# A change to a kernel

A Trainium2 kernel in Tile. Each change is traced through the code before it is run; then its result is given, and at the end why.

## The inputs

From the reference program:

~~~python
D_MODEL = 1024
BATCH = 1
SEQ = 512
DEPTH = 1
HEAD_DIM = 64
ROPE_THETA = 500000.0
ROT_DIM = HEAD_DIM // 4
Q_BLOCK = 128
NEG_INF = -1e30
DIFF_HEADS = 4
DIFF_QK_DIM = HEAD_DIM
DIFF_V_DIM = 2 * HEAD_DIM
MLA_HEADS = 8
MLA_Q_RANK = 384
MLA_KV_RANK = 256
MLA_NOPE_DIM = 64
MLA_ROPE_DIM = 32
MLA_V_DIM = 64
DIL_PATTERNS = ((128, 1), (512, 4), (2048, 16))
DIL_GROUPS = len(DIL_PATTERNS)
DIL_HEADS = 4
DIL_QK_DIM = HEAD_DIM
DIL_V_DIM = 2 * HEAD_DIM
BRANCH_A = DIFF_HEADS * DIFF_V_DIM
BRANCH_B = MLA_HEADS * MLA_V_DIM
BRANCH_C = DIL_HEADS * DIL_V_DIM
N_BRANCHES = 3
IN_SIZES = (DIFF_HEADS * 2 * DIFF_QK_DIM, DIFF_HEADS * 2 * DIFF_QK_DIM, DIFF_HEADS * DIFF_V_DIM,
            MLA_Q_RANK, MLA_KV_RANK, MLA_ROPE_DIM,
            DIL_GROUPS * DIL_HEADS * DIL_QK_DIM, DIL_GROUPS * DIL_HEADS * DIL_QK_DIM,
            DIL_GROUPS * DIL_HEADS * DIL_V_DIM,
            N_BRANCHES * D_MODEL)
IN_WIDTH = int(sum(IN_SIZES))
N_EXPERTS = 16
TOP_K = 2
~~~

The reference program's inputs, by name, type and shape:

~~~text
x: float32 [1, 512, 1024]
positions: int32 [1, 512]
ln_in_g: float32 [1024]
ln_in_b: float32 [1024]
w_in: float32 [1, 1024, 8352]
b_gate: float32 [1, 3072]
lam_q1: float32 [1, 64]
lam_k1: float32 [1, 64]
lam_q2: float32 [1, 64]
lam_k2: float32 [1, 64]
diff_norm_g: float32 [1, 128]
mla_q_norm_g: float32 [1, 384]
mla_kv_norm_g: float32 [1, 256]
w_mla_qb: float32 [1, 384, 768]
w_mla_kvb: float32 [1, 256, 1024]
w_branch_a: float32 [1, 512, 1024]
w_branch_b: float32 [1, 512, 1024]
w_branch_c: float32 [1, 512, 1024]
w_out: float32 [1, 1024, 1024]
ln1_g: float32 [1, 1024]
ln1_b: float32 [1, 1024]
router_w: float32 [1024, 16]
router_bias: float32 [16]
w_exp_gate: float32 [1, 16, 1024, 256]
w_exp_up: float32 [1, 16, 1024, 256]
w_exp_down: float32 [1, 16, 256, 1024]
w_sh_gate: float32 [1, 1024, 256]
w_sh_up: float32 [1, 1024, 256]
w_sh_down: float32 [1, 256, 1024]
ln2_g: float32 [1, 1024]
ln2_b: float32 [1, 1024]
~~~

## The kernel

This version passes the check below. Parts that the changes do not touch are left out, as marked.

~~~python
import itertools
import math
from contextlib import ExitStack
import concourse.bass as bass
import concourse.tile as tile
from concourse import mybir
from concourse._compat import with_exitstack
import concourse._compat as _compat
def _warn_once_fixed(msg, *args, **kwargs):
    pass
_compat.warn_once_per_call_stack = _warn_once_fixed
_compat.log.warn_once_per_call_stack = _warn_once_fixed
# ... lines 13 to 19 left out
BF = mybir.dt.bfloat16
I32 = mybir.dt.int32
AF = mybir.ActivationFunctionType
OP = mybir.AluOpType
AX = mybir.AxisListType
PSUM = bass.MemoryType.PSUM
DRAM = bass.MemoryType.DRAM
D = 1024
S = 512
NT = 4
KB = 8
NE = 16
NL = 3
CAP = 128
ALPHA = 2.0 ** 0.25
LAM_INIT = 0.8 - 0.6 * math.exp(-0.0)
WCH = 2048
NEG = -1e30
THETA = 500000.0
# ... lines 39 to 45 stand in the diff
    def __getattr__(self, name):
        return lambda *a, **k: self.ops.append(lambda: getattr(self.engine, name)(*a, **k))
class Body:
    def __init__(self, ctx, tc, a, stop=None, dbg=None, cap=CAP):
        self.ctx, self.tc, self.nc, self.a = ctx, tc, tc.nc, a
        self.stop, self.dbg, self.cap = stop, dbg or {}, cap
        self.alt = 0
# ... lines 53 to 62 left out
    def recip_sqrt_steps(self, pool, v, eps, n):
# ... lines 64 to 67 left out
        nc.vector.tensor_scalar(ve, v, float(eps), None, op0=OP.add)
# ... lines 69 to 76 left out
        nc.vector.scalar_tensor_tensor(y, t, 1.5, y, op0=OP.add, op1=OP.mult)
# ... lines 78 to 84 left out
    def slot_tile(self, kind):
        n = self.wn[kind]
        self.wn[kind] = (n + 1) % sum(b[kind] for _, *b in self.wps)
        for pool, *b in self.wps:
            if n < b[kind]:
                return pool.tile([128, self.wlen], FR if kind in (1, 2) else F32, name=f"w{kind}", bufs=b[kind])
            n -= b[kind]
    def wpools(self, wlen, *pools):
        self.wlen, self.wps, self.wn = wlen, list(pools), [0, 0, 0, 0]
    def wstart(self, src, n, kind=0):
        raw = self.slot_tile(kind)
        self.nc.sync.dma_start(raw[:, :n], src)
        return raw
    def wsplit(self, raw, n, steps=1, eng=None):
        hi, lo = self.slot_tile(1), self.slot_tile(2)
        for i in range(0, n, n // steps):
            cs = slice(i, i + n // steps)
            self.split(hi[:, cs], lo[:, cs], raw[:, cs], eng)
# ... lines 103 to 105 left out
    def split(self, hi, lo, src, eng=None):
        nc = self.nc
        nc.scalar.activation(hi, src, AF.Copy)
        (eng or nc.vector).tensor_sub(lo, src, hi.bitcast(F32))
    def evac(self, out, src):
        self.alt ^= 1
        if self.alt:
            self.nc.scalar.activation(out, src, AF.Copy)
        else:
            self.nc.vector.tensor_copy(out, src)
    def mm_bank(self):
        return self.ps.tile([128, 512], F32, name="mm", bufs=2)
    def tr_bank(self):
        return self.ps.tile([128, 512], F32, name="tr", bufs=2)
    def sc_bank(self):
        return self.ps.tile([128, 512], F32, name="sc", bufs=2)
    def pv_bank(self):
        return self.ps.tile([128, 512], F32, name="pv", bufs=1)
    def consts(self):
        nc, tc, ctx = self.nc, self.tc, self.ctx
        cp = self.cp = ctx.enter_context(tc.tile_pool(name="consts", bufs=1))
# ... lines 127 to 129 left out
        self.ps = ctx.enter_context(tc.tile_pool(name="psum", bufs=1, space=PSUM))
# ... lines 131 to 134 left out
        nc.gpsimd.dma_start(self.inv, self.a["inv_freq"].to_broadcast([128, 24]))
        self.jp = cp.tile([128, 128], I32, name="jp")
        nc.gpsimd.iota(self.jp, pattern=[[1, 128]], base=0, channel_multiplier=-1)
        self.idf = cp.tile([128, 128], F32, name="idf")
        nc.vector.tensor_scalar(self.idf, self.jp, 0.0, None, op0=OP.is_equal)
        self.idr = cp.tile([128, 128], FR, name="idr")
        nc.vector.tensor_scalar(self.idr, self.jp, 0.0, None, op0=OP.is_equal)
    def rope_tables(self):
# ... lines 143 to 152 left out
        v.tensor_tensor(f["ang"], posf[:, :, None].to_broadcast(sh), inv[:, None, :].to_broadcast(sh), op=OP.mult)
        def rnd(out, src, scale):
            v.tensor_scalar(out, src, scale, None, op0=OP.mult)
            v.tensor_scalar(out, out, 12582912.0, None, op0=OP.add)
            v.tensor_scalar(out, out, -12582912.0, None, op0=OP.add)
# ... lines 158 to 177 left out
        v.tensor_scalar(f["t"], f["t"], -1.0, math.pi / 2, op0=OP.mult, op1=OP.add)
# ... lines 179 to 181 left out
    def masks(self):
        nc, cp = self.nc, self.cp
        dm = self.jp
        mk = cp.tile([128, 9, 128], BF, name="mk")
# ... lines 186 to 204 left out
    def vectors(self):
# ... lines 206 to 217 left out
        nc.gpsimd.dma_start(lam, a["lam"].to_broadcast([128, 256]))
# ... lines 219 to 221 left out
        nc.vector.reduce_sum(sm, pr, axis=AX.X)
# ... lines 223 to 225 left out
        nc.vector.tensor_scalar(self.nlam, self.nlam, -LAM_INIT, None, op0=OP.add)
# ... lines 227 to 230 left out
    def ln_norm(self, pool, x, gb):
        nc = self.nc
        st = pool.tile([128, 2, 6], F32, name="ln_st", bufs=2)
        for i in range(2):
            nc.vector.bn_stats(st[:, i, :], x[:, i * 512:(i + 1) * 512])
        mv = pool.tile([128, 2], F32, name="ln_mv", bufs=2)
        nc.vector.bn_aggr(mv, st)
# ... lines 238 to 240 left out
        nc.scalar.activation(x, x, AF.Identity, scale=rs, bias=nm)
        nc.vector.tensor_mul(x, x, gb[:, 0])
        nc.gpsimd.tensor_add(x, x, gb[:, 1])
    def to_T(self, x, c, hi, lo):
        nc = self.nc
        for g in range(2):
            p = self.tr_bank()
            for k in range(4):
                kb = 4 * g + k
                nc.tensor.transpose(p[:, k * 128:(k + 1) * 128], x[:, kb * 128:(kb + 1) * 128], self.idf)
# ... lines 251 to 253 left out
    def ln_in(self):
        nc, tc, a = self.nc, self.tc, self.a
        self.xctx = ExitStack()
        xp = self.xctx.enter_context(tc.tile_pool(name="xnT", bufs=1, side="right", reuse_waits="tile"))
# ... lines 258 to 261 left out
        self.xn_dram = self.dp.tile([NT, 128, D], F32, name="xn_dram")
        with tc.tile_pool(name="ln0", bufs=1) as lp:
            xs = []
            xin = a["x"].rearrange("(i c) d -> c i d", c=NT)
            for c in range(NT):
                xt = lp.tile([128, D], F32, name="x_in", bufs=NT)
                nc.sync.dma_start(xt, xin[c])
                xs.append(xt)
            gb = lp.tile([128, 2, D], F32, name="gb")
            nc.sync.dma_start(gb, a["ln_in"].to_broadcast([128, 2 * D]))
# ... lines 272 to 276 left out
    def proj(self, src, ncols, use):
# ... lines 278 to 280 left out
        for c2 in range(2):
            p = self.mm_bank().rearrange("p (c n) -> p c n", c=2)
# ... lines 283 to 289 left out
    def rope(self, q, nh, off, half, coff):
        g = self.nc.gpsimd
        sh = [128, NT, nh, half]
        cs = self.cos[:, :, None, coff:coff + half].to_broadcast(sh)
        sn = self.sin[:, :, None, coff:coff + half].to_broadcast(sh)
        x1 = q[:, :, :, off:off + half]
        x2 = q[:, :, :, off + half:off + 2 * half]
        t = [self.qp.tile([128, 128], F32, name=f"rt{i}", bufs=1)[:, :NT * nh * half]
             .rearrange("p (c h d) -> p c h d", c=NT, h=nh) for i in range(4)]
        g.tensor_tensor(t[0], x1, cs, op=OP.mult)
        g.tensor_tensor(t[1], x2, sn, op=OP.mult)
        g.tensor_tensor(t[2], x2, cs, op=OP.mult)
        g.tensor_tensor(t[3], x1, sn, op=OP.mult)
        g.tensor_tensor(x1, t[0], t[1], op=OP.subtract)
# ... lines 304 to 395 left out
        for half in range(2):
# ... lines 397 to 430 left out
        nc.scalar.activation(sq, sq, AF.Exp, scale=-0.5)
        nc.vector.scalar_tensor_tensor(o, o, self.dng, sq, op0=OP.mult, op1=OP.mult)
        nc.gpsimd.dma_start(self.out_dram[h], o)
    def latent_proj(self, i):
# ... lines 435 to 441 left out
        def use(c2, p):
            cs = slice(2 * c2, 2 * c2 + 2)
# ... lines 444 to 501 left out
    def attn_b(self, pr, i, prj):
        nc = self.nc
        qf, kf, V = prj
        scale = 96 ** -0.5
# ... lines 506 to 515 left out
        for half in range(2):
# ... lines 517 to 541 left out
    def attn_c(self, h, q, k, Vs):
        nc = self.nc
        pv = self.pv_bank()
        for half in range(2):
# ... lines 546 to 582 left out
            for l in range(2):
                c = 2 * half + l
# ... lines 585 to 592 left out
        else:
            o = self.E()[:, :S]
            nc.scalar.activation(o, pv, AF.Copy)
# ... lines 596 to 617 left out
    def gm_bank(self):
        return self.ps.tile([128, 512], F32, name="gm", bufs=1)
    def gate(self, e, j):
# ... lines 621 to 623 left out
        p = self.gm_bank()
# ... lines 625 to 627 left out
        nc.scalar.activation(t, p, AF.Tanh, scale=0.5, bias=self.hbg[:, n:n + 1])
# ... lines 629 to 638 left out
    def branch_mm(self, p, j, w, outs, ks):
        cs = slice(j % 2 * 128, (j % 2 + 1) * 128)
        w = [t[:, :1024].rearrange("p (k n) -> p k n", k=4) for t in w]
        for k in ks:
            self.mm3(p, w[0][:, k, cs], w[1][:, k, cs], *outs[k], k == 0, k == 3)
    def gated(self, p, t, u=None):
        self.nc.vector.scalar_tensor_tensor(t, t, 1.0, p, op0=OP.add, op1=OP.mult)
        if u is not None:
            self.nc.gpsimd.tensor_add(t, t, u)
    def store_branch(self, e):
        nc = self.nc
        outs = [self.branch_out(e, k) for k in range(4)]
        for j in range(8):
# ... lines 652 to 659 left out
            p = self.gm_bank()
# ... lines 661 to 663 left out
    def last_branch(self):
# ... lines 665 to 667 left out
        banks = [self.mm_bank, self.mm_bank, self.gm_bank, self.mm_bank, self.mm_bank, self.sc_bank, self.sc_bank,
                 self.gm_bank]
        def begin(j):
# ... lines 671 to 676 left out
            else:
                g[j] = [self.ap.tile([128, S], F32, name="gt", bufs=2) for _ in range(2)]
# ... lines 679 to 684 left out
        for j in range(8):
            self.branch_mm(p[j], j, w[j // 2], outs, range(3, 4))
            t, u = g[j]
            nc.vector.scalar_tensor_tensor(t, t, 1.0, p[j], op0=OP.add, op1=OP.mult)
            (nc.vector if j > 5 else nc.gpsimd).tensor_add(t, t, u)
            nc.scalar.activation(self.xh[:, j], t, AF.Copy, scale=0.5)
# ... lines 691 to 694 left out
    def mix(self):
# ... lines 696 to 700 left out
        xp = pool("x1")
        self.x1 = [xp.tile([128, D], F32, name=f"x1{c}") for c in range(NT)]
        self.wp = pool("w2")
        self.wpools(WCH, (self.wp, 3, 4, 4, 1))
        self.yp = pool("ys")
# ... lines 706 to 708 left out
        self.gb1 = pool("gb1", gctx).tile([128, 2, D], F32, name="gb1")
        with tc.manual_schedule():
            raw = [self.wstart(a["w_out"][q], WCH) for q in range(2)]
            for c in range(NT):
                nc.sync.dma_start(self.x1[c], self.xn_dram[c])
            raw += [self.wstart(a["w_out"][q], WCH) for q in range(2, 4)]
            nc.sync.dma_start(self.gb1, a["ln1"].to_broadcast([128, 2 * D]))
        W = {}
        self.st = [self.lnp.tile([128, 4, 6], F32, name=f"st{c}") for c in range(NT)]
        def wout(q):
            W[q] = [t.rearrange("p (k n) -> p k n", k=KB) for t in self.wsplit(raw[q], WCH, 1 if q else 4)]
        def part(q, c):
            p = self.mm_bank()
# ... lines 722 to 725 left out
            xs = self.x1[c][:, q * 256:(q + 1) * 256]
            nc.vector.scalar_tensor_tensor(xs, xs, ALPHA, p[:, :256], op0=OP.mult, op1=OP.add)
            nc.vector.bn_stats(self.st[c][:, q], xs)
        wout(0)
        wout(1)
        for c in range(NT):
            part(0, c)
        wout(2)
        for c in range(NT):
            part(1, c)
        wout(3)
        self.moe_loads()
        self.rest = lambda: self.region(part, gctx, pool)
    def region(self, part, gctx, pool):
        nc, a = self.nc, self.a
        shw, xT, ps, hs, hT, oh, ix = [], {}, {}, {}, {}, {}, {}
        self.xg, self.eraw, self.eW, self.rs1 = {}, {}, {}, {}
        raw = [self.wstart(a["w_sh"][k], WCH, k // 2 * 3) for k in range(3)]
        self.estart(0, range(2))
        self.estart(1, range(1))
        def token(t, n):
            if t == "P":
                part(n // 10, n % 10)
# ... lines 749 to 754 left out
            elif t == "T":
                xT[n] = self.x_T(self.x1[n], self.xp2 if n == 2 else None)
            elif t == "R":
                nc.scalar.dma_start(self.x1_dram[n * 128:(n + 1) * 128], self.x1[n])
                self.ln1_logits(n, *xT[n])
            elif t == "b":
# ... lines 761 to 764 left out
                self.estart(0, range(2, 3))
                self.estart(1, range(1, 3))
                self.estart(2, range(2))
            elif t == "c":
                gctx.close()
                self.ep = pool("ex", side="right")
# ... lines 771 to 774 left out
            elif t in "GMN":
                if t != "N":
                    ps[n] = self.mm_bank()
                self.ffn_in(*xT[n], shw, ps[n], range(*{"G": (0, 8), "M": (0, 4), "N": (4, 8)}[t]))
                if n == 2 and t != "M":
# ... lines 780 to 782 left out
                    self.estart(2, range(2, 3))
# ... lines 784 to 787 left out
            elif t == "D":
                x = self.x1[n]
                def use(half, y):
                    xs = x[:, half * 512:(half + 1) * 512]
                    nc.vector.scalar_tensor_tensor(xs, xs, ALPHA, y, op0=OP.mult, op1=OP.add)
# ... lines 793 to 801 left out
            elif t == "o":
                oh[n] = self.gather_oh(n)
            elif t == "i":
                self.xg[n] = self.gather_rows(self.gather_ix(oh.pop(n)))
            elif t == "m":
                self.moe_consts()
            elif t == "X":
                self.exT = {0: self.x_T(self.xg.pop(0))}
# ... lines 810 to 814 left out
        self.run(ORDER)
    def run(self, order):
        for s in order.split():
            self.token(s[0], int(s[1:] or 0))
    def token(self, t, n):
        self.region_step(t, n)
    def estart(self, e, ks):
        self.eraw.setdefault(e, {}).update({k: self.wstart(self.a["w_exp"][e, k], WCH, k // 2 * 3) for k in ks})
    def esplit(self, e, k, eng=None):
        self.eW.setdefault(e, {})[k] = self.wsplit(self.eraw[e][k], WCH, eng=eng)
    def moe_loads(self):
        nc, a, rp = self.nc, self.a, self.lnp
        self.rw = rp.tile([128, KB, 16], F32, name="rw")
        nc.gpsimd.dma_start(self.rw, a["router_w"])
        self.rb = rp.tile([128, NE], F32, name="rb")
        nc.gpsimd.dma_start(self.rb, a["router_bias"].to_broadcast([128, NE]))
    def moe_consts(self):
        nc, rw, rp = self.nc, self.rw, self.lnp
        self.rhl = rp.tile([128, KB, 32], FR, name="rhl")
        nc.vector.tensor_copy(self.rhl[:, :, 0:16], rw)
        nc.vector.tensor_sub(self.rhl[:, :, 16:32], rw, self.rhl[:, :, 0:16].bitcast(F32))
        self.lg = rp.tile([128, NT, NE], F32, name="lg")
        it = self.xp.tile([128, 256], F32, name="h", bufs=2)[:, :128].bitcast(I32)
        nc.gpsimd.iota(it, pattern=[[1, 128]], base=1, channel_multiplier=0)
        self.itf = rp.tile([128, 128], F32, name="itf")
# ... lines 840 to 845 stand in the diff
        nc.vector.tensor_scalar(self.pw, self.itf[:, :NE], -1.0, NE + 1.0, op0=OP.mult, op1=OP.add)
        self.eb = rp.tile([128, NE], F32, name="eb")
        nc.vector.tensor_scalar(self.eb, self.itf[:, :NE], float(CAP), -float(CAP), op0=OP.mult, op1=OP.add)
        self.tk = rp.tile([128, NT, 2], BF, name="tk")
        pi = rp.tile([128, 1], I32, name="pi")
        nc.gpsimd.iota(pi, pattern=[[0, 1]], base=0, channel_multiplier=1)
        for c in range(NT):
            nc.vector.tensor_copy(self.tk[:, c, 0:1], pi)
            nc.vector.memset(self.tk[:, c, 1:2], 128.0 * c)
        self.x1_dram = self.dp.tile([S, D], F32, name="x1_dram")
        self.ys_dram = self.dp.tile([(NE - NL) * CAP, D], F32, name="ys_dram")
    def ln1_norm(self, c):
        nc, x = self.nc, self.x1[c]
        mv = self.lnp.tile([128, 2], F32, name="ln_mv", bufs=2)
        nc.vector.bn_aggr(mv, self.st[c])
# ... lines 861 to 864 left out
    def ln1_apply(self, c):
        nc, x = self.nc, self.x1[c]
        rs, nm = self.rs1[c]
        for i in range(2):
            cs = slice(i * 512, (i + 1) * 512)
            nc.scalar.activation(x[:, cs], x[:, cs], AF.Identity, scale=rs, bias=nm)
    def ln1_scale(self, c):
        nc, x, gb = self.nc, self.x1[c], self.gb1
        for i in range(2):
            cs = slice(i * 512, (i + 1) * 512)
            nc.vector.tensor_mul(x[:, cs], x[:, cs], gb[:, 0, cs])
            (nc.vector if c == NT - 1 else nc.gpsimd).tensor_add(x[:, cs], x[:, cs], gb[:, 1, cs])
    def ln1_logits(self, c, xh, xl):
        nc = self.nc
        p = self.pv_bank()
# ... lines 880 to 885 left out
    def route(self, tiles):
        nc, v = self.nc, self.nc.vector
        n = len(tiles)
        ts = slice(tiles[0], tiles[0] + n)
        new = self.lnp.tile
        def R(*sh):
            self.cnt = getattr(self, "cnt", 0) + 1
            return new([128, *sh], F32, name=f"r{self.cnt}")
        if tiles[0] == 0:
            for k in ("rs", "o1", "o2", "sel"):
                setattr(self, k, new([128, NT, NE], BF if k == "sel" else F32, name="r_" + k))
        s, o1, o2 = [t[:, ts] for t in (self.rs, self.o1, self.o2)]
        b = R(n, NE)
        nc.scalar.activation(s, self.lg[:, ts], AF.Exp, scale=-1.0)
        v.tensor_scalar(s, s, 1.0, None, op0=OP.add)
        v.reciprocal(s, s)
        v.tensor_add(b, s, self.rb[:, None, :].to_broadcast([128, n, NE]))
        g = b.rearrange("p c (g k) -> p (c g) k", k=4)
        P = R(4 * n, 6)
# ... lines 905 to 907 left out
        gs, pen = R(n, 4), R(n, 4)
        v.reduce_max(gs.rearrange("p c g -> p (c g)"), P, axis=AX.X)
        def first_max(o, src, m, op=OP.is_equal, scale=None):
            sh = list(src.shape)
            w = self.pw[:, None, :sh[2]].to_broadcast(sh)
            mx = R(n)
            if n == 1:
                v.reduce_max(mx, src, axis=AX.X)
                v.scalar_tensor_tensor(o[:, 0], src[:, 0], mx, self.pw[:, :sh[2]], op0=OP.is_equal, op1=OP.mult)
                v.reduce_max(mx, o, axis=AX.X)
                v.tensor_scalar(o[:, 0], o[:, 0], mx, scale, op0=op, op1=OP.mult if scale else OP.bypass)
                return
            v.reduce_max(mx, src, axis=AX.X)
            v.tensor_tensor(o, src, mx[:, :, None].to_broadcast(sh), op=OP.is_equal)
            v.tensor_tensor(o, o, w, op=OP.mult)
            v.reduce_max(mx, o, axis=AX.X)
            v.tensor_tensor(o, o, mx[:, :, None].to_broadcast(sh), op=op)
            if scale:
                v.tensor_scalar(o, o, scale, None, op0=OP.mult)
        first_max(pen, gs, None, OP.not_equal, -1e30)
        v.tensor_tensor(g, g, pen.rearrange("p c g -> p (c g)")[:, :, None].to_broadcast([128, 4 * n, 4]), op=OP.add)
        first_max(o1, b, None)
        v.scalar_tensor_tensor(b, o1, -3e30, b, op0=OP.mult, op1=OP.add)
        first_max(o2, b, None)
        v.tensor_add(self.sel[:, ts], o1, o2)
    def route_ranks(self):
        nc, v, sel = self.nc, self.nc.vector, self.sel
        p = self.pv_bank()
# ... lines 936 to 942 left out
        self.rkm = self.lnp.tile([128, NT, NE], F32, name="r_rkm")
        v.scalar_tensor_tensor(self.rkm.rearrange("p a b -> p (a b)"), p[:, :64], 1.0,
                               sel.rearrange("p a b -> p (a b)"), op0=OP.add, op1=OP.mult)
        self.rk = self.lnp.tile([128, 5, NE], F32, name="r_rk")
        nc.scalar.activation(self.rk.rearrange("p a b -> p (a b)"), p[:, :80], AF.Copy)
    def route_late(self):
# ... lines 949 to 951 left out
        def R(*sh, dt=F32):
            self.cnt += 1
            return self.lnp.tile([128, *sh], dt, name=f"r{self.cnt}")
        ok, se, u = R(NT, NE), R(NT, NE), R(NT, NE)
        v.tensor_scalar(ok, rk, float(self.cap), None, op0=OP.is_lt)
        far = R(NT, NE)
        v.tensor_copy(far, ok)
        v.memset(far[:, :, NE - NL:], 0.0)
        v.tensor_add(se, rk, self.eb[:, None, :].to_broadcast([128, NT, NE]))
        v.tensor_mul(se, se, far)
        w = [R(NT), R(NT)]
        self.slot = []
        for k, o in enumerate((o1, o2)):
            v.tensor_mul(u, o, s)
            v.reduce_sum(w[k], u, axis=AX.X)
            v.tensor_mul(u, o, se)
            f, i = R(NT), R(NT, dt=I32)
            v.reduce_sum(f, u, axis=AX.X)
            v.tensor_copy(i, f)
            self.slot.append(i)
        tot = R(NT)
# ... lines 973 to 975 left out
        self.wlast = R(NL, NT)
        for k, o in enumerate((o1, o2)):
            v.tensor_mul(w[k], w[k], tot)
            l = self.wlast if k == 0 else R(NL, NT)
            lt = l.rearrange("p e c -> p c e")
            v.tensor_mul(lt, o[:, :, NE - NL:], ok[:, :, NE - NL:])
            v.tensor_tensor(lt, lt, w[k][:, :, None].to_broadcast([128, NT, NL]), op=OP.mult)
            if k:
                v.tensor_add(self.wlast, self.wlast, l)
            v.tensor_mul(u, o, far)
            f = R(NT)
# ... lines 987 to 992 stand in the diff
        for k, o in enumerate((o1, o2)):
            v.tensor_mul(u, o, ok)
            v.tensor_tensor(u, u, w[k][:, :, None].to_broadcast([128, NT, NE]), op=OP.mult)
            if k == 0:
                v.tensor_copy(ov, u)
            else:
                v.tensor_add(ov, ov, u)
        self.over_dram = self.dp.tile([NE, 128, NT], F32, name="over_dram")
        g.dma_start(self.over_dram.rearrange("e p c -> p e c"), over)
        m, self.most = R(1), R(1, dt=I32)
        v.reduce_max(m, self.rk[:, 4], axis=AX.X)
        v.tensor_copy(self.most, m)
    def tick(self, n=1):
        for op in self.late[:n]:
# ... lines 1007 to 1013 stand in the diff
    def gather_ix(self, oh):
        p = self.pv_bank()
        for c in range(NT):
            self.nc.tensor.matmul(p[:, :2], oh[:, c], self.tk[:, c], start=(c == 0), stop=(c == NT - 1))
        return p
    def gather_rows(self, p):
        nc = self.nc
        f = self.ep.tile([128, 1], F32, name="ixf", bufs=3)
# ... lines 1022 to 1028 stand in the diff
    def x_T(self, x, pool=None):
        xh, xl = [(pool or self.xp).tile([128, KB, 128], FR, name=n, bufs=1 if pool else 2) for n in ("xgh", "xgl")]
        self.to_T(x, 0, xh, xl)
        return xh, xl
    def ffn_in(self, xh, xl, W, p=None, kbs=range(KB)):
        p = self.mm_bank() if p is None else p
        for kb in kbs:
# ... lines 1036 to 1044 left out
    def ffn_hT(self, h):
        nc = self.nc
        t = self.tr_bank()
        for k in range(2):
            nc.tensor.transpose(t[:, k * 128:(k + 1) * 128], h[:, k * 128:(k + 1) * 128], self.idf)
        hT = self.xp.tile([128, 2, 128], F32, name="hT", bufs=6)
        nc.scalar.activation(hT, t[:, :256].rearrange("p (a b) -> p a b", a=2), AF.Copy)
        return hT
    def ffn_out(self, hT, w, use):
        w = w.rearrange("p (k n) -> p k n", k=2)
        for half in range(2):
            y = self.sc_bank()
            cs = slice(half * 512, (half + 1) * 512)
            for k in range(2):
                self.nc.tensor.matmul(y, hT[:, k], w[:, k, cs], start=k == 0, stop=k == 1)
            use(half, y)
    def ffn(self, xh, xl, W, use):
        self.ffn_out(self.ffn_hT(self.ffn_act(self.ffn_in(xh, xl, W))), W[2], use)
    def ffn_weights(self, src):
# ... lines 1064 to 1079 stand in the diff
                    xs = self.x1[c][:, half * 512:(half + 1) * 512]
                    nc.vector.scalar_tensor_tensor(xs, y, g[:, c:c + 1], xs, op0=OP.mult, op1=OP.add)
                self.ffn(xh, xl, W, use)
        out = a["out"].rearrange("(i c) d -> c i d", c=NT)
        for c in range(NT):
            x, st = self.x1[c], self.lnp.tile([128, 2, 6], F32, name="ln_st", bufs=2)
            halves = [x[:, h * 512:(h + 1) * 512] for h in range(2)]
            for h in range(2):
                nc.vector.bn_stats(st[:, h], halves[h])
            self.all(self.ln_chain(x, st, halves))
            self.all(self.ln_scale(x, self.gb2, out[c], False))
    def experts(self):
        nc = self.nc
# ... lines 1093 to 1099 stand in the diff
                w = self.wsl[e]
                def use(half, y):
                    cs = slice(half * 512, (half + 1) * 512)
# ... lines 1103 to 1108 stand in the diff
                    nc.scalar.activation(ys[:, half * 512:(half + 1) * 512], y, AF.Copy)
            self.ffn_out(hT.pop(e), self.eraw[e][2], use)
            if e < NE - NL:
                nc.gpsimd.dma_start(self.ys_dram[e * CAP:(e + 1) * CAP], ys)
# ... lines 1113 to 1121 stand in the diff
            if nxt and e:
# ... lines 1123 to 1162 stand in the diff
        for c in range(NT):
            ys = self.slot_tile(3 if c == 1 else 0).rearrange("p (k n) -> p k n", k=2)
            for k in range(2):
                self.nc.gpsimd.indirect_dma_start(
                    out=ys[:, k], out_offset=None, in_=self.ys_dram,
# ... lines 1168 to 1218 stand in the diff
        out = self.a["out"].rearrange("(i c) d -> c i d", c=NT)
        chain, scale = {}, {}
        for c in range(NT + 1):
            small, big = chain.get(c - 1, iter(())), scale.get(c - 2, iter(()))
            if c < NT:
# ... lines 1224 to 1234 stand in the diff
                    self.step(small, 2)
                else:
                    self.step(small, 2)
                    self.step(big, 1)
            self.step(small, 99)
            self.step(big, 99)
        self.step(scale[NT - 1], 99)
    def all(self, ops):
        for _ in ops:
            pass
    def step(self, ops, n):
        for _ in range(n):
            next(ops, None)
    def ln_chain(self, o, st, y):
        nc = self.nc
        mv = self.lnp.tile([128, 2], F32, name="ln_mv", bufs=2)
        nc.vector.bn_aggr(mv, st)
        yield
        rs = yield from self.recip_sqrt_steps(self.lnp, mv[:, 1:2], 1e-5, 1)
        nm = self.lnp.tile([128, 1], F32, name="ln_nm", bufs=2)
        nc.vector.scalar_tensor_tensor(nm, mv[:, 0:1], -1.0, rs, op0=OP.mult, op1=OP.mult)
        for i in range(2):
            nc.scalar.activation(o[:, i * 512:(i + 1) * 512], y[i], AF.Identity, scale=rs, bias=nm)
    def ln_scale(self, x, gb, out, last):
        nc = self.nc
        for i in range(2):
            cs = slice(i * 512, (i + 1) * 512)
            nc.vector.tensor_mul(x[:, cs], x[:, cs], gb[:, 0, cs])
            (nc.vector if last else nc.gpsimd).tensor_add(x[:, cs], x[:, cs], gb[:, 1, cs])
            if last:
                nc.sync.dma_start(out[:, cs], x[:, cs])
# ... lines 1266 to 1290 left out
def layout(inp):
    import numpy as np
    i = {k: np.asarray(v) for k, v in inp.items()}
    r = {}
    r["x"] = i["x"].reshape(S, D)
# ... lines 1296 to 1298 left out
    r["ln_in"] = np.stack([i["ln_in_g"], i["ln_in_b"]]).reshape(1, 2 * D)
    w = i["w_in"][0].reshape(KB, 128, -1)
    def blk(*parts):
        b = np.concatenate([w[:, :, o:o + n] for o, n in parts], axis=2)
# ... lines 1303 to 1321 left out
    r["w_mla"] = np.concatenate([qb.transpose(2, 1, 0, 3).reshape(4, 128, 576), kvb], axis=2)
# ... lines 1323 to 1330 left out
    r["ln1"] = np.stack([i["ln1_g"][0], i["ln1_b"][0]]).reshape(1, 2 * D)
    r["ln2"] = np.stack([i["ln2_g"][0], i["ln2_b"][0]]).reshape(1, 2 * D)
    r["router_w"] = i["router_w"].reshape(KB, 128, NE).transpose(1, 0, 2).reshape(128, KB * NE)
    r["router_bias"] = i["router_bias"].reshape(1, NE)
    def gated(g, u, d):
        n = g.shape[0]
        gu = np.concatenate([g, u], axis=2).reshape(n, 2, 4, 128, 512).transpose(0, 1, 3, 2, 4).reshape(n, 2, 128, WCH)
        d = d.reshape(n, 1, 2, 128, D).transpose(0, 1, 3, 2, 4).reshape(n, 1, 128, WCH)
        return np.concatenate([gu, d], axis=1)
    r["w_sh"] = gated(i["w_sh_gate"], i["w_sh_up"], i["w_sh_down"])[0]
    r["w_exp"] = gated(i["w_exp_gate"][0], i["w_exp_up"][0], i["w_exp_down"][0])
    return {k: np.ascontiguousarray(v) for k, v in r.items()}
def kernel(**inputs):
# ... lines 1344 to 1348 left out
    for name, v in layout(inputs).items():
        arrays[f"in_{name}"] = v
        aps[name] = nc.dram_tensor(f"in_{name}", v.shape, mybir.dt.from_np(v.dtype), kind="ExternalInput").ap()
    aps["out"] = nc.dram_tensor("out_0", (S, D), F32, kind="ExternalOutput").ap()
# ... lines 1353 to 1355 left out
    return np.asarray(r.results[0]["out_0"]).reshape(1, S, D)
~~~

## The check

Each version is built for the chip and then run in the instruction-level simulator with its race detector on. The run must end, and the outputs must be finite and agree with the reference within bounds. A version can fail by a data race, a semaphore race, a deadlock, NaN or inf, wrong values, a read of memory that it has not written, or a refusal by the build. The simulator fills memory that was never written with NaN and refuses most reads of bytes that still belong to an earlier tile. Tile gives a tile its slot at its first write; tiles of one tag take their slots in the order in which the code first writes them, while other ready work may be reordered; a deadlock over slots is found when the kernel is built. The race detector takes semaphore waits and drains, with what follows from them, as order. Queue order serves between TensorE's matmuls and transposes, except in the row-tile case below; on another engine it does not order a compute instruction's write after an earlier compute instruction's read, whatever the distance. It also counts as data races, when nothing orders them, two engines on one PSUM bank and 32-partition quadrant, reads included; two matmuls from different row tiles of one tiling mode into one bank and quadrant; and two Pool instructions in which different Q7 cores both read or both write the same 16 partitions, the cores being counted from each operand's start partition. A wait on an engine's compute instruction covers its earlier compute instructions. Most reads of SBUF or PSUM bytes last written under another tensor's name are refused, padding included.

## Change 1, to the kernel above

~~~diff
--- before.py
+++ after.py
@@ -39,7 +39,10 @@
 PLAN = "P0 P1 S0 A0 P2 S2 A1 P3 P4 S3 A2 P5 S5 A3 L0 L1 L2 N T Q0 H0 H1 Q1 H2 H3 Q2 H4 H5 Q3 H6 H7 P6 P7 S6 P8 S7 P9 C0 P10 S9 P11 S10 P12 C1 P13 S12 P14 S13 P15 C2 P16 S15 P17 S16 C3"
 ORDER = ("u0 m u1 P20 P21 P30 a0 A0 P22 g0 P31 a1 A1 P23 g1 P32 T0 a2 A2 P33 b g2 a3 T1 A3 R0 M0 g3 R1 c T2 s0 N0 R2 f0 s1 T3 M1 R3 r N1 M2 f1 "
          "h0 N2 k o0 M3 i0 f2 h1 o1 N3 i1 S10 X f3 h2 S11 h3")
+E0 = 4
 AFTER = {0: "o2 i2", 2: "D0", 4: "D1", 6: "D2", 8: "D3"}
+def AHEAD(e):
+    return [e + 3] if e < E0 else [e + 3, e + 4] if e == E0 else [e + 4]
 class Recorder:
     def __init__(self, engine, ops):
         self.engine, self.ops = engine, ops
@@ -840,6 +843,8 @@
         nc.gpsimd.tensor_copy(self.itf, it)
         self.Lm = rp.tile([128, 128], BF, name="Lm")
         nc.vector.tensor_scalar(self.Lm, self.jp, 0.0, None, op0=OP.is_gt)
+        self.idb = rp.tile([128, 128], BF, name="idb")
+        nc.vector.tensor_scalar(self.idb, self.jp, 0.0, None, op0=OP.is_equal)
         self.on = rp.tile([128, 128], BF, name="on")
         nc.vector.memset(self.on, 1.0)
         self.pw = rp.tile([128, NE], F32, name="pw")
@@ -987,6 +992,12 @@
             v.reduce_sum(f, u, axis=AX.X)
             v.tensor_mul(f, f, w[k])
             self.w.append(f)
+        self.wl3 = R(NL, NT, 3, dt=BF)
+        for i in range(3):
+            part = self.wl3[:, :, :, i]
+            v.tensor_copy(part, self.wlast)
+            if i < 2:
+                v.tensor_sub(self.wlast, self.wlast, part)
         over = R(NE, NT)
         v.tensor_scalar(ok, ok, -1.0, 1.0, op0=OP.mult, op1=OP.add)
         ov = over.rearrange("p e c -> p c e")
@@ -1007,7 +1018,7 @@
             op()
         self.late = self.late[n:]
     def gather_oh(self, e):
-        oh = self.ep.tile([128, NT, 128], BF, name="ohx", bufs=2)
+        oh = self.ep.tile([128, NT, 128], BF, name="ohx", bufs=1)
         self.nc.vector.tensor_tensor(oh, self.itf[:, None, :].to_broadcast([128, NT, 128]),
                                      self.rkm[:, :, e, None].to_broadcast([128, NT, 128]), op=OP.is_equal)
         return oh
@@ -1022,7 +1033,7 @@
         nc.vector.reduce_sum(f, p[:, :2], axis=AX.X)
         ix = self.ep.tile([128, 1], I32, name="ix", bufs=3)
         nc.vector.tensor_copy(ix, f)
-        xg = self.ep.tile([128, D], F32, name="xg", bufs=3)
+        xg = self.ep.tile([128, D], F32, name="xg", bufs=4)
         nc.gpsimd.indirect_dma_start(out=xg, out_offset=None, in_=self.x1_dram,
                                      in_offset=bass.IndirectOffsetOnAxis(ap=ix[:, :1], axis=0))
         return xg
@@ -1064,16 +1075,16 @@
         return [self.wload(src[i], WCH) for i in range(2)] + [self.wstart(src[2], WCH, 3)]
     def overflow(self):
         nc, a = self.nc, self.a
-        for (c, half), y in self.yt.items():
+        for (c, half), (y, _) in self.yt.items():
             nc.vector.tensor_copy(self.x1[c][:, half * 512:(half + 1) * 512], y)
-        free = itertools.cycle(self.yt.values())
+        free = itertools.cycle(y for y, _ in self.yt.values())
         self.mm_bank = self.tr_bank = self.sc_bank = lambda: next(free)
         with self.tc.For_i(0, NE, 1) as e:
             g = self.ep.tile([128, NT], F32, name="over_g", bufs=1)
             nc.sync.dma_start(g, self.over_dram[bass.ds(e, 1)].rearrange("e p c -> p (e c)"))
             W = self.ffn_weights([a["w_exp"][bass.ds(e, 1), i].rearrange("e p n -> p (e n)") for i in range(3)])
             for c in range(NT):
-                x = self.ep.tile([128, D], F32, name="xg", bufs=3)
+                x = self.ep.tile([128, D], F32, name="xg", bufs=4)
                 nc.sync.dma_start(x, self.x1_dram[c * 128:(c + 1) * 128])
                 xh, xl = self.x_T(x)
                 def use(half, y):
@@ -1093,7 +1104,7 @@
         xg, W, split = self.xg, self.eW, self.esplit
         xT, hT = self.exT, {}
         self.yl, self.ohT, self.wsl, self.yt = {}, {}, {}, {}
-        def out(e):
+        def out(e, between=()):
             if e >= NE - NL:
                 t = self.slot_tile(1 if e == NE - 1 else 2)
                 hi, lo = self.yl[e] = (t[:, :D], t[:, D:])
@@ -1103,6 +1114,8 @@
                     nc.scalar.activation(hi[:, cs], y, AF.Copy, scale=w)
                     nc.vector.scalar_tensor_tensor(lo[:, cs], y, w, hi[:, cs].bitcast(F32), op0=OP.mult,
                                                    op1=OP.subtract)
+                    if between:
+                        between[half]()
             else:
                 ys = self.yp.tile([128, D], F32, name="ys", bufs=2)
                 def use(half, y):
@@ -1113,9 +1126,10 @@
         self.route_late()
         for e in range(NE):
             nxt = e + 1 if e + 1 < NE else None
-            oh = None
             if e + 3 < NE:
-                self.estart(e + 3, range(3))
+                self.estart(e + 3, range(2))
+            if 3 <= e + 2 < NE:
+                self.estart(e + 2, range(2, 3))
             if e == NE - 2:
                 rows = self.back()
             p = self.ffn_in(*xT.pop(e), W[e])
@@ -1123,40 +1137,48 @@
                 for k in range(2):
                     split(nxt, k)
                     self.tick()
-            if e + 3 < NE:
-                oh = self.gather_oh(e + 3)
+            self.run(AFTER.get(e, ""))
+            ahead = [n for n in AHEAD(e) if n < NE]
+            if ahead:
+                oh = self.gather_oh(ahead[0])
                 self.tick()
-            self.run(AFTER.get(e, ""))
             if e == NE - 2:
                 self.last_T(e, ohw)
+                ohw = None
             if e in (NE - 3, NE - 2):
-                ohw = self.last_oh(2 * e - NE + 3)
-            if nxt is None:
-                self.gb2 = self.slot_tile(1).bitcast(F32).rearrange("p (k n) -> p k n", k=2)
-                nc.sync.dma_start(self.gb2, self.a["ln2"].to_broadcast([128, 2 * D]))
-                self.combine(rows, range(2))
+                ohw = self.gather_oh(2 * e - NE + 3)
             h = self.ffn_act(p)
             self.tick()
-            if nxt is None:
-                self.combine(rows, range(2, 3))
             if nxt:
                 xT[nxt] = self.x_T(xg.pop(nxt))
             if e:
                 out(e - 1)
             hT[e] = self.ffn_hT(h)
             self.tick()
-            if oh is not None:
-                xg[e + 3] = self.gather_rows(self.gather_ix(oh))
+            for n in ahead:
+                if oh is None:
+                    oh = self.gather_oh(n)
+                xg[n] = self.gather_rows(self.gather_ix(oh))
+                oh = None
             if e in (NE - 3, NE - 2):
                 self.last_T(2 * e - NE + 3, ohw)
+                ohw = None
             if e == NE - 3:
-                ohw = self.last_oh(e + 1)
+                ohw = self.gather_oh(e + 1)
             if e == 10:
                 self.tick(99)
+        self.gb2 = self.slot_tile(1).bitcast(F32).rearrange("p (k n) -> p k n", k=2)
+        nc.gpsimd.dma_start(self.gb2, self.a["ln2"].to_broadcast([128, 2 * D]))
         for half in range(2):
             self.to_tokens(0, half)
-        out(NE - 1)
-        self.combine(rows, range(3, NT))
+        self.combine(rows, 0, range(2))
+        out(NE - 1, [lambda: self.combine(rows, 1, range(1)), lambda: self.combine(rows, 1, range(1, 2))])
+        for half in range(2):
+            self.to_tokens(0, half, 1)
+        for half in range(2):
+            self.to_tokens(1, half)
+        for c in range(2, NT):
+            self.combine(rows, c, range(2))
         self.ln2()
     def back(self):
         rows = []
@@ -1168,51 +1190,45 @@
                     in_offset=bass.IndirectOffsetOnAxis(ap=self.slot[k][:, c:c + 1], axis=0))
             rows.append(ys)
         return rows
-    def combine(self, rows, tiles):
-        nc = self.nc
-        for c in tiles:
-            x = self.x1[c]
-            for k in range(2):
-                y, w = rows[c][:, k], self.w[k][:, c:c + 1]
-                if c == NT - 1:
-                    nc.scalar.activation(y, y, AF.Copy, scale=w)
-                    nc.gpsimd.tensor_add(x, x, y)
-                else:
-                    nc.vector.scalar_tensor_tensor(x, y, w, x, op0=OP.mult, op1=OP.add)
-    def last_oh(self, e):
-        oh = self.yp.tile([128, NT, 128], F32, name="ohw", bufs=1)
-        self.nc.vector.tensor_tensor(oh, self.itf[:, None, :].to_broadcast([128, NT, 128]),
-                                     self.rkm[:, :, e, None].to_broadcast([128, NT, 128]), op=OP.is_equal)
-        return oh
+    def combine(self, rows, c, ks):
+        nc, x = self.nc, self.x1[c]
+        for k in ks:
+            y, w = rows[c][:, k], self.w[k][:, c:c + 1]
+            if c >= 2:
+                nc.scalar.activation(y, y, AF.Copy, scale=w)
+                nc.gpsimd.tensor_add(x, x, y)
+            else:
+                nc.vector.scalar_tensor_tensor(x, y, w, x, op0=OP.mult, op1=OP.add)
     def last_T(self, e, oh):
         nc = self.nc
         p, q = self.pv_bank(), self.gm_bank()
         for c in range(NT):
-            nc.tensor.transpose(p[:, c * 128:(c + 1) * 128], oh[:, c], self.idf)
-        for c in range(NT):
-            nc.tensor.matmul(q[:, :1], oh[:, c], self.wlast[:, e - NE + NL, c, None], start=c == 0, stop=c == NT - 1)
+            nc.tensor.matmul(p[:, c * 128:(c + 1) * 128], oh[:, c], self.idb, start=True, stop=True)
+            nc.tensor.matmul(q[:, :3], oh[:, c], self.wl3[:, e - NE + NL, c], start=c == 0, stop=c == NT - 1)
         if not self.ohT:
             self.ohs = self.slot_tile(0).bitcast(FR).rearrange("p (e n) -> p e n", e=4)
         self.ohT[e] = self.ohs[:, e - NE + NL]
         nc.scalar.activation(self.ohT[e], p, AF.Copy)
         self.wsl[e] = self.lnp.tile([128, 1], F32, name="wsl", bufs=NL)
-        nc.vector.tensor_copy(self.wsl[e], q[:, :1])
-    def to_tokens(self, c, half, end=False):
+        nc.vector.reduce_sum(self.wsl[e], q[:, :3], axis=AX.X)
+    def to_tokens(self, c, half, stage=0):
         nc = self.nc
         ts, cs = slice(c * 128, (c + 1) * 128), slice(half * 512, (half + 1) * 512)
-        y = self.yt.get((c, half))
-        for e in range(NE - NL, NE - 1) if y is None else ():
-            for part in self.yl[e]:
-                if y is None:
-                    bank = (self.gm_bank, self.pv_bank, self.mm_bank, self.mm_bank, self.sc_bank, self.sc_bank,
-                            self.tr_bank, self.tr_bank)[2 * c + half]
-                    y = self.yt[c, half] = bank()
-                nc.tensor.matmul(y, self.ohT[e][:, ts], part[:, cs], start=e == NE - NL and part is self.yl[e][0],
-                                 stop=False)
-        if end:
-            nc.tensor.matmul(y, self.idf, self.x1[c][:, cs], start=False, stop=False)
-            for i, part in enumerate(self.yl[NE - 1]):
-                nc.tensor.matmul(y, self.ohT[NE - 1][:, ts], part[:, cs], start=False, stop=i == 1)
+        done = self.yt.get((c, half), (None, -1))
+        y = done[0]
+        if y is None:
+            bank = (self.gm_bank, self.pv_bank, self.mm_bank, self.mm_bank, self.sc_bank, self.sc_bank, self.tr_bank,
+                    self.tr_bank)[2 * c + half]
+            y = bank()
+        for i in range(done[1] + 1, stage + 1):
+            if i == 1:
+                nc.tensor.matmul(y, self.idf, self.x1[c][:, cs], start=False, stop=False)
+                continue
+            for e in range(NE - NL, NE - 1) if i == 0 else (NE - 1,):
+                for part in self.yl[e]:
+                    nc.tensor.matmul(y, self.ohT[e][:, ts], part[:, cs], start=e == NE - NL and part is self.yl[e][0],
+                                     stop=e == NE - 1 and part is self.yl[e][1])
+        self.yt[c, half] = y, max(stage, done[1])
         return y
     def ln2(self):
         nc, gb = self.nc, self.gb2
@@ -1224,11 +1240,11 @@
                 if c % 2 == 0:
                     xo = self.slot_tile(2).bitcast(F32).rearrange("p (c n) -> p c n", c=2)
                 st = self.lnp.tile([128, 2, 6], F32, name="ln_st", bufs=2)
-                chain[c] = self.ln_chain(xo[:, c % 2], st, [self.yt.get((c, h)) or self.to_tokens(c, h) for h in range(2)])
+                chain[c] = self.ln_chain(xo[:, c % 2], st, [self.to_tokens(c, h) for h in range(2)])
                 scale[c] = self.ln_scale(xo[:, c % 2], gb, out[c], c == NT - 1)
             for half in range(2):
                 if c < NT:
-                    y = self.to_tokens(c, half, True)
+                    y = self.to_tokens(c, half, 2)
                     self.step(small, 2)
                     nc.vector.bn_stats(st[:, half, :], y)
                     self.step(big, 1)
~~~

### Trace

1. Hunks in order.
- `E0`, `AHEAD`: gathers at e+3 up to e=4, then e+4.
- `idb`: BF identity in `lnp`, from `jp`.
- `wl3` [128,3,4,3] BF: three-part split of `wlast`.
- `ohx` bufs 2→1 (pool `ep`); `xg` bufs 3→4 at both sites.
- `overflow`: `yt` values become tuples.
- `experts`: `estart` split (kind 0 at e+3, kind 3 at e+2); `AFTER` moved before `gather_oh`; `last_oh` replaced by `gather_oh`; `gb2` moved after the loop, onto gpsimd; new tail order.
- `combine` per tile and k; c>=2 on ScalarE and GpSimd.
- `last_T`: matmuls with `idb` into `pv`, `q[:, :3]` into `gm`, `reduce_sum`.
- `to_tokens` in stages 0, 1, 2; `ln2` calls it.

2. Does every expert get gathered once? ORDER gathers 0 and 1, AFTER[0] gathers 2. AHEAD: e=0→3, 1→4, 2→5, 3→6, 4→7,8, 5→9, 11→15, 12→16 (dropped by `n < NE`). All sixteen are covered. At e=12, `ahead` is empty and `oh` is None from e=11 and is never used.

3. Does `ohx` with one slot cycle? ORDER runs "o0 M3 i0 … o1 N3 i1", each consumed before the next is written. At e=0, "o2 i2" now runs before `gather_oh(3)`, so oh2 is read by `gather_ix` first. At e=4: oh7, `gather_ix(oh7)`, then oh8. At e=13: oh13, `last_T(13)`, oh14. At e=14: `last_T(14)`, then `gather_oh(15)` (2·14−16+3=15), then `last_T(15)`. Every reader precedes the next writer in program order.

4. `xg` with four slots. xg0 is read at X. During e, `x_T(xg.pop(e+1))` precedes the gathers of `ahead`. At e=4, xg5 is popped, 6 is live, 7 and 8 join: three live. At e=5, 6 is popped and 9 joins. At e=11: 13, 14, 15. Four slots suffice. Space per partition: `xg` +4096 B, `ohx` −1024 B, `ohw` −2048 B, `idb` +256 B, `wl3` 72 B, about 1.4 KiB net. The total cannot be formed from the printed lines.

5. Weight slots. `wpools(WCH, (self.wp, 3, 4, 4, 1))` is printed. A later `wpools` call may stand in omitted lines 771–774 and 780–782.
- Kind 3: the sequence sh2, e0..e15 is unchanged; e15's load is at e=13. Each load from e3 on is issued one trip later than before, which relaxes slot pressure. At e=14, `back()` takes one kind-3 tile as before. Expert 2's k=2 stays in the region, hence `3 <= e + 2`.
- Kind 0 order is unchanged: rows 0, 2, 3, then `ohs`. With `if not self.ohT`, `ohs` is allocated at `last_T(13)` in e=13, before `back()`, in both versions.
- Kind 1: `gb2` was allocated after `ffn_in` of e=15 and is now allocated after `out(14)`, which takes kind 2. The sequence `gb2`, `yl[15]` holds, and both evict hi weights whose readers are earlier `ffn_in` matmuls.
- Kind 2: yl13, yl14, xo, xo, unchanged in order.

6. Longer lifetimes of `rows`. `combine(rows, 1, …)` now reads rows[1] (kind 3) inside `out(15)`, whose matmuls read `eraw[15][2]`. In the old version rows[1] was written at e=14 while `eraw[13..15][2]` were pending, and no kind-3 tile follows rows[1] on the main path. Nothing waits on its release except `overflow`, which comes later. Rows 0, 2, 3 likewise have no later kind-0 tile. No cycle arises here.

7. PSUM slots in the tail.
- (0,0) takes `gm` and (0,1) takes `pv`. Their previous holders are `p`, `q` of `last_T(15)`, read at e=14.
- `out(15)` uses two `sc` banks, evacuated by `use`.
- (1,h) take both `mm` slots. The last holders are p14 and p15, read by `ffn_act`.
- c=2 takes `sc` and c=3 takes `tr` in `ln2`, after their last readers.
- Eight banks hold eight tiles.

8. Accumulation flags in `to_tokens`. Stage 0 has `start` true only for e=13, part 0. Stage 1 adds `idf @ x1[c]`. Stage 2 adds e=15, with `stop` on part 1. For (0,0): stage 0 stores (y,0); the call with stage 1 runs i=1; the `ln2` list call with stage 0 runs `range(2,1)`, which is empty, and keeps max=1; stage 2 runs i=2. For c=1: i=0, then i=1,2. For c=2,3: i=0 in the list call, then i=1,2. Each term is added once, and each group owns a whole bank.

9. Is `x1[c]` complete before stage 1 reads it? c=0: `combine(rows, 0, range(2))` precedes `to_tokens(0, half, 1)`. c=1: `between[0]` adds k=0 and `between[1]` adds k=1, before `ln2`. c=2,3: the loop comes before `self.ln2()`. D0–D3 finish by e=8. Tile tracks these read-after-write edges, including GpSimd's `tensor_add(x, x, y)` twice in a row on the same partitions. `y` there is F32 SBUF (kind 0), which is legal for GpSimd.

10. `last_T`. `matmul(p[...], oh[:, c], self.idb)` computes ohᵀ·I, the transpose, exact for 0/1 in BF, with fp32 output. Four `start=True` matmuls share `pv`. The Trainium skill, "PSUM — Partial Sum Buffer", states that first_mm clears bits rather than data, so the earlier column blocks survive when nothing accumulates onto them. The interleaved `q` group lies in the `gm` bank, so its bits stay set over c=0..3. Both operands are BF. `self.wl3[:, e-13, c]` is [128,3], starting at element (l·4+c)·3, which is aligned to 2 bytes as "SBUF — State Buffer" requires. `reduce_sum` reads exactly the three written columns into F32. `itf` holds 1..128, as in `last_oh`.

11. `wl3` values and timing. Each copy rounds to BF and the subtraction leaves the fp32 residue, so three parts give about 24 bits and sum to the original. The other reader of `wlast` was the removed matmul; `self.w` uses `w[k]`. If `v` is the Recorder, the lambdas bind `part` and `self.wlast` at call time. Five more queued ops delay later ones, but `tick(99)` at e=10 flushes up to 99 before `last_T` at e=13 and `back()` at e=14. The earlier version queued roughly 55 ops, well under that limit. All twelve (l,c) triples are written in full by i=0,1,2.

12. `idb` is written in token "m", early in ORDER, under its own name. The `gb2` DMA: the F32 view of an FR tile takes an F32 source on the GpSimd queue, which also allows a cast. The 2048 columns match `2 * D`. It sits behind the `back()` gathers on that queue and waits for e=14's weight readers. `overflow` unpacks the tuples correctly.

13. Weighing. No step reached a fault on any schedule. The remaining risks are SBUF space (+1.4 KiB, unsummed) and omitted pool lines. The riskiest new access is the single `ohx` slot, closed by `self.run(AFTER.get(e, ""))` standing before `gather_oh(ahead[0])`, together with the `start=True` matmuls into `pv`, which never accumulate. The version is forecast to pass.

Verdict before the run: it passes the check (chance of passing: 77 in 100).

### Result

The version passed the check.

## Why change 1 passed

A near version deadlocked:

~~~text
DeadlockException: Deadlock detected!
Tile w0_9003 (needed by I-9004, InstDMACopy from kernel.py::99) is waiting for a slot of tag 'w0' (without tag= or offset=, a tile's tag is its name) of pool 'w2' (bufs=3); all of that tag's slots are held by w0_8477, w0_8479, w0_8917.
Tile ohx_8949 (needed by I-8950, InstTensorTensor from kernel.py::1022) is waiting for a slot of tag 'ohx' (without tag= or offset=, a tile's tag is its name) of pool 'ex' (bufs=1); all of that tag's slots are held by ohx_8946.
If the tiles on a line above must be live at the same time, raise bufs= for their tag or give some of them another tag.
[cut]
~~~

From that version to this one (the hunks that bear on the fault; 6 others are left out):

~~~diff
--- before.py
+++ after.py
@@ -40,5 +40,5 @@
 ORDER = ("u0 m u1 P20 P21 P30 a0 A0 P22 g0 P31 a1 A1 P23 g1 P32 T0 a2 A2 P33 b g2 a3 T1 A3 R0 M0 g3 R1 c T2 s0 N0 R2 f0 s1 T3 M1 R3 r N1 M2 f1 "
          "h0 N2 k o0 M3 i0 f2 h1 o1 N3 i1 S10 X f3 h2 S11 h3")
-E0 = 99
+E0 = 4
 AFTER = {0: "o2 i2", 2: "D0", 4: "D1", 6: "D2", 8: "D3"}
 def AHEAD(e):
@@ -1136,19 +1138,16 @@
                     split(nxt, k)
                     self.tick()
-            ohs = [(n, self.gather_oh(n)) for n in AHEAD(e) if n < NE]
-            self.tick()
             self.run(AFTER.get(e, ""))
+            ahead = [n for n in AHEAD(e) if n < NE]
+            if ahead:
+                oh = self.gather_oh(ahead[0])
+                self.tick()
             if e == NE - 2:
                 self.last_T(e, ohw)
+                ohw = None
             if e in (NE - 3, NE - 2):
                 ohw = self.gather_oh(2 * e - NE + 3)
-            if nxt is None:
-                self.gb2 = self.slot_tile(1).bitcast(F32).rearrange("p (k n) -> p k n", k=2)
-                nc.sync.dma_start(self.gb2, self.a["ln2"].to_broadcast([128, 2 * D]))
-                self.combine(rows, range(2))
             h = self.ffn_act(p)
             self.tick()
-            if nxt is None:
-                self.combine(rows, range(2, 3))
             if nxt:
                 xT[nxt] = self.x_T(xg.pop(nxt))
@@ -1157,16 +1156,28 @@
             hT[e] = self.ffn_hT(h)
             self.tick()
-            for n, oh in ohs:
+            for n in ahead:
+                if oh is None:
+                    oh = self.gather_oh(n)
                 xg[n] = self.gather_rows(self.gather_ix(oh))
+                oh = None
             if e in (NE - 3, NE - 2):
                 self.last_T(2 * e - NE + 3, ohw)
+                ohw = None
             if e == NE - 3:
                 ohw = self.gather_oh(e + 1)
             if e == 10:
                 self.tick(99)
+        self.gb2 = self.slot_tile(1).bitcast(F32).rearrange("p (k n) -> p k n", k=2)
+        nc.gpsimd.dma_start(self.gb2, self.a["ln2"].to_broadcast([128, 2 * D]))
         for half in range(2):
             self.to_tokens(0, half)
-        out(NE - 1)
-        self.combine(rows, range(3, NT))
+        self.combine(rows, 0, range(2))
+        out(NE - 1, [lambda: self.combine(rows, 1, range(1)), lambda: self.combine(rows, 1, range(1, 2))])
+        for half in range(2):
+            self.to_tokens(0, half, 1)
+        for half in range(2):
+            self.to_tokens(1, half)
+        for c in range(2, NT):
+            self.combine(rows, c, range(2))
         self.ln2()
     def back(self):
~~~

The weakest place is the single slot of `ohx` (`bufs=1`): each one-hot tile must be read by `gather_ix` or `last_T` before the next is written. The deciding rule is Tile's slot rule applied to the code: tiles of one tag are first written in code order.

The near version ran `ohs = [(n, self.gather_oh(n)) ...]` before `self.run(AFTER.get(e, ""))`. With `E0 = 99`, trip e=0 writes expert 3's one-hot, and then "o2 i2" needs the slot for expert 2's. Expert 3's tile is freed only by `gather_ix(oh)` at the end of the trip. That call's `pv` tile (`bufs=1`) comes after the `pv` tile of "i2", which needs expert 2's one-hot, so the waits form a cycle.

The message shows `ohx_8949` waiting on `ohx_8946`, likely experts 2 and 3. The `w0_9003` wait is likely a consequence. The original kernel had the same order, protected by `bufs=2`.

This version runs `AFTER` first and then writes only `gather_oh(ahead[0])`. At e=4, `if oh is None: oh = self.gather_oh(n)` writes expert 8's tile after expert 7's has been read; no run without that deferral at `E0 = 4` is shown.

On a chip. No chip run of this version is shown, and a pass in the simulator leaves that open.

The trace in hindsight. The forecast was right. Step 3 decided it: "o2 i2" now precedes `gather_oh(3)`.

False steps:
- Steps 4 and 13, "1.4 KiB": 4096−1024−2048+256+72 = 1352 B, about 1.3 KiB.
- Step 5, "rows 0, 2, 3, then `ohs`": `ohs` comes first, at e=13; `back()` runs at e=14.
- Step 7, "`p`, `q`": the order is swapped; in `last_T`, `q` holds `gm` and `p` holds `pv`.
- Step 11, "roughly 55 ops": the printed lines of `route_late` issue 38, plus the few left out.

Steps 5, 6 and 12 rested on left-out pool lines for the slot counts. Step 7 rested on the left-out `ffn_act`, and step 11 on a guess that `v` is the Recorder. The pass settles the doubts about SBUF space and weight-slot cycles.

To carry over. When a tag drops to `bufs=1`, list every write of that tag in code order, including those reached through token strings such as `AFTER`. Check that each tile's last reader comes before the next tile's first write.
